# A change to a kernel

A Trainium2 kernel in raw Bass. Each change is traced through the code before it is run; then its result is given, and at the end why.

## The inputs

From the reference program:

~~~python
D_MODEL = 1024
BATCH = 1
SEQ = 2048
DEPTH = 1
DEC_BATCH = 8
DEC_SEQ = 1
PAST_LEN = 4096
PAGE_SIZE = 128
D_MIX = 2 * D_MODEL
D_ATTN = D_MIX // 2
D_SSD = D_MIX - D_ATTN
HEAD_DIM = 64
N_ATTN_HEADS = D_ATTN // HEAD_DIM
PATTERNS = ((128, 1), (512, 4), (2048, 16))
WINDOW_MAX = 2048
BLK = 128
N_BUCKETS = 32
MAX_DISTANCE = WINDOW_MAX
SSD_HEAD_DIM = 64
N_SSD_HEADS = D_SSD // SSD_HEAD_DIM
D_STATE = 128
N_GROUPS = 2
HEADS_PER_GROUP = N_SSD_HEADS // N_GROUPS
CONV_W = 4
CONV_DIM = D_SSD + 2 * N_GROUPS * D_STATE
CHUNK = 128
DT_MIN = 0.001
DT_MAX = 0.1
D_IN_PROJ = 4 * D_ATTN + D_SSD + CONV_DIM + N_SSD_HEADS
EPS = 1e-6
kernel_name = "hybrid_dilated_swa_ssd_step"
_drawn_inputs = setup_inputs
def setup_inputs(seed: int = 0) -> dict:
    key = jax.random.key(seed)
    ks = jax.random.split(key, 18)
    f32 = jnp.float32
    win_buf = min(WINDOW_MAX, PAST_LEN)
    def gain(k, n):
        return 1.0 + 0.02 * jax.random.normal(k, (DEPTH, n), f32)
    u = jax.random.uniform(ks[10], (DEPTH, N_SSD_HEADS), f32)
    dt0 = jnp.exp(u * (math.log(DT_MAX) - math.log(DT_MIN)) + math.log(DT_MIN))
    dt_bias = dt0 + jnp.log(-jnp.expm1(-dt0))
    return {
        "x_prompt": jax.random.normal(ks[0], (BATCH, SEQ, D_MODEL), f32),
        "x_sample": jax.random.normal(ks[1], (DEC_BATCH, DEC_SEQ, D_MODEL), f32),
        "cache_win_k": jax.random.normal(ks[2], (DEPTH, DEC_BATCH, win_buf, N_ATTN_HEADS, HEAD_DIM), f32),
        "cache_win_v": jax.random.normal(ks[3], (DEPTH, DEC_BATCH, win_buf, N_ATTN_HEADS, HEAD_DIM), f32),
        "state_conv": jax.random.normal(ks[4], (DEPTH, DEC_BATCH, CONV_W - 1, CONV_DIM), f32),
        "state_ssm": 0.5 * jax.random.normal(ks[5], (DEPTH, DEC_BATCH, N_SSD_HEADS, SSD_HEAD_DIM, D_STATE), f32),
        "norm_w": gain(ks[6], D_MODEL),
        "w_in": jax.random.normal(ks[7], (DEPTH, D_MODEL, D_IN_PROJ), f32) * D_MODEL ** -0.5,
        "q_norm_w": gain(ks[8], HEAD_DIM),
        "k_norm_w": gain(ks[9], HEAD_DIM),
        "rel_bias": 0.5 * jax.random.normal(ks[11], (N_BUCKETS, N_ATTN_HEADS), f32),
        "conv_w": jax.random.normal(ks[12], (DEPTH, CONV_W, CONV_DIM), f32) * CONV_W ** -0.5,
        "conv_b": 0.01 * jax.random.normal(ks[13], (DEPTH, CONV_DIM), f32),
        "dt_bias": dt_bias,
        "a_log": jnp.log(jax.random.uniform(ks[14], (DEPTH, N_SSD_HEADS), f32, 1.0, 16.0)),
        "d_skip": gain(ks[15], N_SSD_HEADS),
        "ssd_norm_w": gain(ks[16], D_SSD),
        "w_out": jax.random.normal(ks[17], (DEPTH, D_MIX, D_MODEL), f32) * D_MIX ** -0.5,
    }
def setup_inputs(seed=0):
    import zlib
    import numpy as np
    out = dict(_drawn_inputs(seed))
    spreads = {}
    factors = {'q_norm_w': 8.0, 'rel_bias': 2.922, 'conv_b': 3.1, 'd_skip': 8.0, 'ssd_norm_w': 4.983}
    for name, (base, spread) in spreads.items():
        noise = np.random.default_rng([zlib.crc32(name.encode()), seed]).standard_normal(out[name].shape)
        drawn = base * np.exp(spread * noise) if base else spread * noise
        out[name] = __import__('jax').numpy.asarray(drawn.astype(out[name].dtype))
    for name, factor in factors.items():
        out[name] = (out[name] * factor).astype(out[name].dtype)
    return out
~~~

## The kernel

This version passes the check below. Parts that the changes do not touch are left out, as marked.

~~~python
import math
from contextlib import ExitStack
import numpy as np
import concourse.bass as bass
from concourse import mybir
F32 = mybir.dt.float32
F32R = mybir.dt.float32r
ALU = mybir.AluOpType
ACTF = mybir.ActivationFunctionType
AX = mybir.AxisListType
P = 128
D = 1024
SEQ = 2048
NB = 8
TOK = SEQ + NB
TILES = SEQ // P
KT = D // P
H = 16
HD = 64
# ... lines 20 to 25 left out
DILATIONS = (1, 4, 16)
# ... lines 27 to 29 left out
SLAB = 256
SHIFTS = 3 * P
BIAS_AT = ((0, 2 * P), (2 * P, 2 * P), (4 * P, P))
BIAS_W = 5 * P
RING = 4
def with_axes(ap, axes, offset=0):
    return bass.AP(tensor=ap.tensor, offset=ap.offset + offset, ap=[list(ap.ap[0])] + [list(a) for a in axes])
def spread(ap, n):
    return bass.AP(tensor=ap.tensor, offset=ap.offset, ap=[list(a) for a in ap.ap] + [[0, n]])
def repeat(ap, n):
    return bass.AP(tensor=ap.tensor, offset=ap.offset, ap=[list(ap.ap[0]), [0, n]] + [list(a) for a in ap.ap[1:]])
def rows_of(ap, n):
    return bass.AP(tensor=ap.tensor, offset=ap.offset, ap=[[0, n]] + [list(a) for a in ap.ap])
class Chain:
    def __init__(self, engine, done):
        self.engine, self.done, self.base, self.count = engine, done, 0, 0
# ... lines 46 to 49 left out
def project(nc, io, scr):
    with ExitStack() as outer:
        def sb(ctx, name, shape, dt=F32):
            return ctx.enter_context(nc.sbuf_tensor(name, shape, dt))
# ... lines 54 to 60 left out
        def load_columns(pool, at, b, width=SLAB):
            pool.dma_start(w_raw[:, b, :, 0:width], w_cols[:, :, bass.ds(at, width)]).then_inc(w_loaded[b], 16)
# ... lines 63 to 68 left out
        with ExitStack() as ctx:
# ... lines 70 to 93 left out
            def _(sp):
# ... lines 95 to 98 left out
                def store_v1(n, b):
                    sp.wait_ge(v1_copied, n + 1)
                    sp.dma_start(io["v_out"][bass.ds(n * P, P), D - 2 * SLAB:D], v1_out[:, b, :]).then_inc(v1_stored[b], 16)
# ... lines 102 to 106 left out
                with sp.Fori(2, TILES // 2) as j:
                    for b in range(2):
                        sp.wait_ge(normed, 2 * j + b - 1)
                        sp.dma_start(xin[:, b, :], io["x_all"][bass.ds((2 * j + b) * P, P), :]).then_inc(x_loaded[b], 16)
                        store_v1(2 * j + b - 4, b)
                sp.wait_ge(normed, TILES - 1)
                sp.dma_start(xin[0:NB, 0, :], io["x_all"][SEQ:TOK, :]).then_inc(x_loaded[0], 16)
# ... lines 114 to 120 left out
            def _(act):
                def square(n, j, b, rows=P, first=False):
# ... lines 123 to 125 left out
                    act.activation(hn[0:rows, b, :], xin[0:rows, b, :], ACTF.Square,
                                   accum_out=ss[0:rows, b:b + 1]).then_inc(squared, 1)
                def take_hi(n, b, rows=P):
                    act.wait_ge(transposed, n + 1)
                    act.copy(hT_hi[:, :, bass.ds(n * P, rows)], hp[b][:, :, 0:rows]).then_inc(hi_done, 1)
                for b in range(2):
                    square(b, 0, b, first=True)
                def copy_v1(n, b, rows=P):
                    act.wait_ge(v1_done, n + 1)
                    act.wait_ge(v1_stored[b], 16 * (n // 2 + 1) if isinstance(n, int) else 8 * (n - b) + 16)
                    act.copy(v1_out[0:rows, b, :], v1_bank[b][0:rows, :]).then_inc(v1_copied, 1)
                take_hi(0, 0)
                for b in range(2):
                    act.wait_ge(w_loaded[b], 16)
                    act.copy(w_hi[:, b, :, :], w_raw[:, b, :, :]).then_inc(v1_high, 1)
# ... lines 141 to 143 left out
                with act.Fori(2, TILES // 2) as j:
                    for b in range(2):
# ... lines 146 to 150 left out
                        act.copy(v1_out[:, b, :], v1_bank[b][:, :]).then_inc(v1_copied, 1)
# ... lines 152 to 158 left out
                act.copy(w_hi[:, 0, :, :], w_raw[:, 0, :, :]).then_inc(first_high, 1)
                copy_v1(TILES, 0, NB)
            @block.gpsimd
            def _(pool):
# ... lines 163 to 166 left out
                def root(n, b, rows):
                    pool.wait_ge(meaned, n + 1)
                    pool.tensor_tensor(rstd[0:rows, b:b + 1], ms[0:rows, b:b + 1], mhalf[0:rows, :], ALU.pow).then_inc(rooted, 1)
# ... lines 170 to 179 left out
            def _(dve):
                def mean(n, b, rows=P):
                    dve.wait_ge(squared, n + 1)
                    dve.tensor_scalar(ms[0:rows, b:b + 1], ss[0:rows, b:b + 1], 1.0 / D, EPS, ALU.mult, ALU.add).then_inc(meaned, 1)
                def scale(n, b, rows=P):
                    dve.wait_ge(rooted, n + 1)
                    dve.scalar_tensor_tensor(out=hn[0:rows, b, :], in0=xin[0:rows, b, :], scalar=rstd[0:rows, b:b + 1],
                                             in1=norm_b[0:rows, :], op0=ALU.mult, op1=ALU.mult).then_inc(normed, 1)
                def take_lo(n, b, rows=P):
                    dve.wait_ge(hi_done, n + 1)
                    part = hT_hi[:, :, bass.ds(n * P, rows)]
                    dve.tensor_tensor(hT_lo[:, :, bass.ds(n * P, rows)], hp[b][:, :, 0:rows], part.bitcast(F32),
                                      ALU.subtract).then_inc(lo_done, 1)
# ... lines 193 to 196 left out
                for b in range(2):
                    dve.wait_ge(v1_high, b + 1)
                    dve.tensor_tensor(w_lo[:, b, :, :], w_raw[:, b, :, :], w_hi[:, b, :, :].bitcast(F32), ALU.subtract).then_inc(v1_split, 1)
# ... lines 200 to 211 left out
                dve.tensor_tensor(w_lo[:, 0, :, :], w_raw[:, 0, :, :], w_hi[:, 0, :, :].bitcast(F32), ALU.subtract).then_inc(first_split, 1)
# ... lines 213 to 243 left out
        with ExitStack() as ctx:
            stage = sb(ctx, "stage", [P, RING, SLAB])
# ... lines 246 to 257 left out
            cached_s = sb(ctx, "cached_s", [P, len(DILATIONS), P])
            banks = [ctx.enter_context(nc.psum_tensor(f"bank{r}", [P, 512], F32)) for r in range(RING)]
            bank_s = ctx.enter_context(nc.psum_tensor("bank_s", [P, SLAB], F32))
            tables = [ctx.enter_context(nc.psum_tensor(f"tab{p}", [P, 512], F32)) for p in range(3)]
            relb = sb(ctx, "relb", [BUCKETS + 1, H])
            xc_in = sb(ctx, "xc_in", [P, TAPS - 1 + SEQ])
            xc = sb(ctx, "xc", [P, SEQ])
# ... lines 265 to 279 left out
            staged = sem("staged")
            stored = [sem(f"stored{r}") for r in range(RING)]
            ident_in = sem("ident_in4")
# ... lines 283 to 288 stand in the diff
            cache_in = [sem(f"cache_in{i}") for i in range(3)]
            row_in, cache_used, cached_stored = sem("row_in"), sem("cache_used"), sem("cached_stored")
            conv_step = sem("conv_step")
# ... lines 292 to 300 left out
            qk_stage = xc[:, :].rearrange("p (n w) -> p n w", w=SLAB)
            qk_parts = xc_in[:, TAPS - 1:TAPS - 1 + SEQ].rearrange("p (x c w) -> p x c w", x=2, c=2)
            NP = len(DILATIONS)
# ... lines 304 to 309 stand in the diff
            TOK_SLABS = G0 // SLAB - 2
            CH_SLABS = (DT0 - G0) // SLAB
            PER = TILES
            GROUPS = SEQ // 512
            CPER = 2 * GROUPS
            ALL_TOK = TOK_SLABS * PER
            NORM = 2 * D // SLAB * PER
# ... lines 317 to 320 left out
            QK_GROUPS = NORM // RING
            @block.gpsimd
            def _(pool):
                def load(s, b, width=SLAB):
                    load_columns(pool, s * SLAB, b, width)
                def split(s, b, width=SLAB, k=None):
                    ks, n = (slice(0, KT), KT) if k is None else (slice(k, k + 1), 1)
                    done = s * KT + (KT if k is None else k + 1)
                    pool.tensor_tensor(w_hi[:, b, ks, 0:width], w_raw[:, b, ks, 0:width], with_axes(zero[:, :], [[0, n], [0, width]]),
                                       ALU.add).then_inc(w_high, n)
                    pool.wait_ge(w_high, done)
                    pool.tensor_tensor(w_lo[:, b, ks, 0:width], w_raw[:, b, ks, 0:width], w_hi[:, b, ks, 0:width].bitcast(F32),
                                       ALU.subtract).then_inc(w_split, n)
# ... lines 334 to 353 left out
                first = NORM // PER
                pool.wait_ge(s_done, first)
                pool.wait_ge(w_loaded[1], 16 * (first // 2 + 2))
                split(first + 1, 1)
                load(first + 3, 1)
# ... lines 359 to 361 left out
                with pool.Fori(first // 2, last) as j:
# ... lines 363 to 378 left out
            def _(pe):
                def sample_rows(s, b, width=SLAB):
                    pe.wait_ge(s_free, s + 1)
                    return product(pe, bank_s[0:NB, 0:width],
                                   lambda k: hT_hi[:, k, SEQ:TOK], lambda k: hT_lo[:, k, SEQ:TOK],
                                   lambda k: w_hi[:, b, k, 0:width], lambda k: w_lo[:, b, k, 0:width])
                def turn(u):
                    pe.wait_ge(staged, RING * (u + 1))
# ... lines 387 to 392 stand in the diff
                pe.wait_ge(ident_in, 16)
                for s in range(TOK_SLABS):
                    pe.wait_ge(w_split, KT * (s + 1))
                    for t in range(TILES):
# ... lines 397 to 406 left out
                        if t % RING == RING - 2 and 1 <= n // RING <= QK_GROUPS:
# ... lines 408 to 411 left out
                pe.wait_ge(qk_split, 2 * QK_GROUPS)
                for p in range(3):
                    pe.matmul(tables[p][0:H, 0:SHIFTS], relb[:, :], bucket_of[:, p, :], start=True, stop=True).then_inc(tab_made, 1)
# ... lines 415 to 434 left out
            def _(act):
                act.sem_inc(bank_free, RING)
                act.sem_inc(s_free, 1)
                def sample_out(s, width=SLAB):
                    act.wait_ge(s_done, s + 1)
                    act.wait_ge(s_stored, 16 * (s + 1))
                    act.copy(stage_s[0:NB, 0:width], bank_s[0:NB, 0:width]).then_inc(s_free, 1)
                def take_high(u):
                    for c in range(2):
                        act.wait_ge(qk_turned, 2 * u + c + 1)
# ... lines 445 to 456 stand in the diff
                with act.Fori(8, 12) as s:
                    with act.Fori(0, PER // RING) as u:
                        for r in range(RING):
                            n = s * PER + RING * u + r
                            act.wait_ge(mm_done, n + 1)
                            act.wait_ge(stored[r], 16 * (s * (PER // RING) + u + 1 - QK_GROUPS))
                            act.activation(stage[:, r, :], banks[r][:, 0:SLAB], ACTF.Silu).then_inc(bank_free, 1)
                    sample_out(s)
                with act.Fori(12, 14) as s:
                    with act.Fori(0, PER // RING) as u:
                        for r in range(RING):
                            n = s * PER + RING * u + r
                            act.wait_ge(mm_done, n + 1)
                            act.wait_ge(stored[r], 16 * (s * (PER // RING) + u + 1 - QK_GROUPS))
                            act.copy(stage[:, r, :], banks[r][:, 0:SLAB]).then_inc(bank_free, 1)
# ... lines 472 to 480 left out
                with act.Fori(0, CONV // SLAB) as s:
                    for c in range(2):
# ... lines 483 to 485 left out
                        for g in range(GROUPS):
                            n = ALL_TOK + G_TILES * GROUPS + m * GROUPS + g
                            act.wait_ge(mm_done, n + 1)
                            act.copy(xc_in[:, TAPS - 1 + g * 512:TAPS - 1 + (g + 1) * 512], banks[g][:, :]).then_inc(bank_free, 1)
# ... lines 490 to 493 left out
                for g in range(GROUPS):
                    act.wait_ge(mm_done, ALL + g + 1)
                    act.copy(xc[0:H, g * 512:(g + 1) * 512], banks[g][0:H, :]).then_inc(bank_free, 1)
                sample_out(N_SLABS, H)
            @block.vector
            def _(dve):
# ... lines 500 to 523 left out
                    if n - 2 * RING >= NORM // 2:
                        dve.wait_ge(k_stored[slot], 16 * ((n - NORM // 2) // (2 * RING)))
                    dve.tensor_tensor(heads4(qk_stage[:, slot, :]), heads4(scaled[:, :]), repeat(qkw[:, kind, :], 4), ALU.mult).then_inc(staged, 1)
# ... lines 527 to 540 stand in the diff
                    dve.wait_ge(qk_stored[c], 16 * QK_GROUPS)
                own = Chain(dve, dv)
                prod = squares[:, 0:2 * HD].rearrange("p (i e) -> p i e", e=HD)
# ... lines 544 to 560 left out
                for p in range(3):
                    dve.wait_ge(tab_made, p + 1)
                    dve.tensor_copy(bias_rows[:, p, :], tables[p][0:H, 0:SHIFTS]).then_inc(tab_copied, 1)
                with dve.Fori(0, CONV // P) as m:
                    dve.wait_ge(xc_stored, 16 * (G_TILES + m + 1))
                    dve.wait_ge(bank_free, RING + ALL_TOK - NORM + (G_TILES + m + 1) * GROUPS)
                    w = cw[:, bass.ds(m, 1), :].rearrange("p a t -> p (a t)")
                    dve.tensor_scalar(xc[:, :], xc_in[:, 0:SEQ], w[:, 0:1], cb[:, bass.ds(m, 1)], ALU.mult, ALU.add).then_inc(conv_step, 1)
                    for i in range(1, TAPS):
                        dve.wait_ge(conv_step, (TAPS - 1) * m + i)
                        dve.scalar_tensor_tensor(out=xc[:, :], in0=xc_in[:, i:i + SEQ], scalar=w[:, i:i + 1], in1=xc[:, :],
                                                 op0=ALU.mult, op1=ALU.add).then_inc(conv_step if i < TAPS - 1 else conv_sum, 1)
            @block.sync
            def _(sp):
# ... lines 575 to 586 left out
                def store_tables():
                    sp.wait_ge(tab_copied, 3)
                    sp.dma_start(scr["rows"].rearrange("h (d u) -> h d u", d=3), bias_rows).then_inc(tab_stored, 16)
                    sp.wait_ge(tab_stored, 16)
                    for p, (at, wide) in enumerate(BIAS_AT):
                        first = p * SHIFTS + P - 1 + 2 * P - wide
                        src = bass.AP(tensor=scr["rows"].tensor, offset=first, ap=[[3 * SHIFTS, H], [-1, P], [1, wide]])
                        sp.dma_start(scr["bias"].rearrange("(h q) n -> h q n", q=P)[:, :, at:at + wide], src).then_inc(tab_spread, 16)
                def sample_store(s, ahead, width=SLAB):
                    sp.wait_ge(s_free, s + 2)
                    sp.dma_start(scr["proj_s"][:, bass.ds(s * SLAB + ahead, width)], stage_s[0:NB, 0:width]).then_inc(s_stored, 16)
                def store_qk(u):
                    kind, slab, quad = u // (QK_GROUPS // 2), u // 4 % 4, u % 4
                    for c in range(2):
                        sp.wait_ge(qk_split, 2 * u + c + 1)
# ... lines 602 to 607 stand in the diff
                        if n >= NORM // 2:
                            sp.wait_ge(staged, n + 1)
                            sp.dma_start(io["k_out"][t * P:(t + 1) * P, s % 4 * SLAB:(s % 4 + 1) * SLAB],
# ... lines 611 to 616 stand in the diff
                for slot in range(2 * RING):
# ... lines 618 to 623 stand in the diff
                    sp.dma_start(qk_s[:, i, :], src).then_inc(qs_loaded, 16)
                def load_cached(i):
                    if i >= 3:
                        sp.wait_ge(cache_used, i - 2)
                    d = DILATIONS[i % NP]
                    row = io["cache_k"][i // NP, WIN - P * d, :]
                    sp.dma_start(slots_s[i % 3], bass.AP(tensor=row.tensor, offset=row.offset, ap=[[d * D, P], [1, D]])).then_inc(cache_in[i % 3], 16)
                def load_row(n):
# ... lines 632 to 634 left out
                    sp.dma_start(row_s, bass.AP(tensor=row.tensor, offset=row.offset, ap=[[0, P], [1, D]])).then_inc(row_in, 16)
# ... lines 636 to 654 left out
                for s, (dst, first) in [(8 + i, (scr["z"], 8)) for i in range(4)] + [(12 + i, (io["v_out"], 12)) for i in range(2)]:
                    for t in range(PER):
                        n = s * PER + t
                        sp.wait_ge(bank_free, RING + n + 1 - NORM)
                        sp.dma_start(dst[t * P:(t + 1) * P, (s - first) * SLAB:(s - first + 1) * SLAB], stage[:, t % RING, :]).then_inc(stored[t % RING], 16)
                        beside(n - NORM)
                    sample_store(s, (Z0 if first == 8 else V0) - first * SLAB)
                store_tables()
                with sp.Fori(0, D // SLAB) as s:
                    for c in range(2):
                        sp.wait_ge(bank_free, RING + ALL_TOK - NORM + (2 * s + c + 1) * GROUPS)
                        sp.dma_start(scr["gT"][bass.ds((2 * s + c) * P, P), :], xc[:, :]).then_inc(xc_stored, 16)
                    sample_store(TOK_SLABS + s, 2 * SLAB)
                with sp.Fori(0, CONV // SLAB) as s:
                    for c in range(2):
# ... lines 670 to 674 left out
                        sp.dma_start(scr["xcT"][bass.ds(m * P, P), :], xc[:, :]).then_inc(xc_stored, 16)
# ... lines 676 to 687 left out
    tiles, at = [], 0
# ... lines 689 to 705 left out
    for half in range(2):
# ... lines 707 to 730 left out
def attend(nc, io, scr):
    tiles, groups, width = attention_plan()
    NG = len(groups)
    NT = len(tiles)
    UNITS = NT // 2
    freed = []
    for n in range(UNITS):
        ends = tiles[2 * n + 2][3] if n < UNITS - 1 else width
        places = range(tiles[2 * n][3], ends, P)
        freed.append(1 + max(g for g, lot in enumerate(groups) if any(at in places for at in lot["blocks"])))
    units_at, placed = {}, 0
    for g in range(NG + 1):
        due = min(UNITS, -(-UNITS * (g + 1) // NG))
# ... lines 744 to 746 left out
        units_at[g] = tuple(range(placed, n if g < NG else UNITS))
# ... lines 748 to 753 left out
    order = [("score", 0, u) for u in range(UNITS)] + [("out", 0, 0)] + [("score", 1, u) for u in range(UNITS)] + [("in", 0, 0)]
    for h in range(H):
        for g in range(NG + 1):
# ... lines 757 to 760 left out
            if h + 2 < H:
                order += [("score", h + 2, u) for u in units_at[g]]
    place = {what: n for n, what in enumerate(order)}
    scores_end = [place["score", h, UNITS - 1] + 1 for h in range(H)]
    VW = HD + TILES * (P + 1) + HD
    with ExitStack() as ctx:
# ... lines 767 to 773 stand in the diff
        bias = sb("bias_sb", [P, 2, BIAS_W])
        score = sb("score", [P, 2, width])
        top = sb("top", [P, 2, NT])
# ... lines 777 to 783 left out
        acc = sb("acc", [P, 2, SEQ])
        recip = sb("recip", [P, SEQ])
        gate = sb("gate", [P, SEQ])
        den_in = sb("den_in", [P, 16])
        minus_one = sb("minus_one", [P, 16])
        front = [ctx.enter_context(nc.psum_tensor(f"front{b}", [P, 512], F32)) for b in range(2)]
        back = [ctx.enter_context(nc.psum_tensor(f"back{b}", [P, 512], F32)) for b in range(2)]
# ... lines 791 to 797 stand in the diff
        gate_loaded = sem("gate_loaded")
        front_ready = sem("front_ready")
        front_free = sem("front_free")
# ... lines 801 to 809 left out
        gated = sem("gated")
# ... lines 811 to 813 left out
        def v_src(p, j):
            d = DILATIONS[p]
            cols = io["v_out"][:, bass.ds(j * P, P)]
# ... lines 817 to 821 left out
        def load_v(eng, p, j):
            src = v_src(p, j)
            dst = v_in[:, p, HD:HD + TILES * (P + 1)].rearrange("i (t c) -> i t c", c=P + 1)[:, :, 0:P]
            if p == 1:
                for b in range(4):
                    eng.dma_start(dst[:, 4 * b:4 * b + 4, :], src[:, b, :, :]).then_inc(v_loaded[p], 16)
            else:
                eng.dma_start(dst, src).then_inc(v_loaded[p], 16)
        V_LOADS = (1, 4, 1)
        def o_rows(b):
            return slice(HD * (1 - b), HD * (2 - b))
        def token_order(ap_of_row, p):
            t, o = ap_of_row.tensor, ap_of_row.offset
# ... lines 835 to 841 left out
        def _(sp):
# ... lines 843 to 847 left out
            def tops_out(h, b):
                sp.wait_ge(front_free, 2 + scores_end[h])
# ... lines 850 to 852 left out
                sp.wait_ge(front_free, 3 + place["out", h, 0])
# ... lines 854 to 917 left out
            recip_back(m, 1)
            store(m, 1)
# ... lines 920 to 932 stand in the diff
                pool.tensor_tensor(acc[o_rows(b), b, :], acc[o_rows(b), b, :], gate[o_rows(b), :], ALU.mult).then_inc(gated, 1)
                pool.wait_ge(gated, h + 1)
            def invert(h):
                pool.wait_ge(den_moved, 64 * h + 32)
                pool.tensor_tensor(den_in[:, :], den_in[:, :], minus_one[:, :], ALU.pow).then_inc(recip_done, 1)
            def normalise(h, b):
# ... lines 939 to 954 stand in the diff
                if h >= 2 and h % 2 == 0:
                    pool.wait_ge(mixed, NG * h)
# ... lines 957 to 963 stand in the diff
                if h >= 1:
                    invert(h - 1)
# ... lines 966 to 973 stand in the diff
        @block.tensor
        def _(pe):
            def front_bank(n_before, b):
                pe.wait_ge(front_free, n_before + 1)
                return front[b]
# ... lines 979 to 992 stand in the diff
                            axes, first = [[d, 2 * P]], P * d * max(blk - 1, 0) + r
                        out = bank[:, 2 * P * s:2 * P * (s + 1)]
                        pe.matmul(out, lhs, with_axes(k_hi[:, b, 0:1], axes, first), start=True, stop=False)
                        last = pe.matmul(out, lhs, with_axes(k_lo[:, b, 0:1], axes, first), start=False, stop=True)
                    last.then_inc(front_ready, 1)
            def maxima_out(h):
                at = place["out", h, 0]
                pe.wait_ge(front_free, 2 + scores_end[h])
                bank = front_bank(at, at % 2)
                pe.transpose(bank[0:TILES, 0:P], top[:, h % 2, 32:48], ident[:, :]).then_inc(front_ready, 1)
            def maxima_in(h):
                at = place["in", h, 0]
                pe.wait_ge(ntop_loaded, 32 * (h + 1))
                bank = front_bank(at, at % 2)
                pe.transpose(bank[:, 0:TILES], ntop_t[:, :], ident[0:TILES, 0:TILES]).then_inc(front_ready, 1)
            def mix(h, b, pair, more=True):
                def turn_lot(g):
# ... lines 1010 to 1013 left out
                    for n, at in enumerate(lot["blocks"]):
                        last = pe.transpose(back[g % 2][:, n * P:(n + 1) * P], score[:, b, at:at + P], ident[:, :])
# ... lines 1016 to 1051 left out
        def _(dve):
            dve.sem_inc(front_free, 2)
            dve.sem_inc(o_out[0], 4)
            def scores(h, b, pair_use, units=range(UNITS), beside=None):
                if 0 in units:
                    dve.wait_ge(bias_loaded[b], 16 * (pair_use + 1))
                for u in units:
# ... lines 1059 to 1061 left out
                    dve.wait_ge(front_ready, place_at + 1)
                    dve.memset(tick[:, b, u:u + 1], 0.0)
                    for s in range(2):
                        n = 2 * u + s
                        p, r, blk, at, prev = tiles[n]
# ... lines 1067 to 1074 left out
            def maxima_out(h):
                at = place["out", h, 0]
                dve.wait_ge(front_ready, at + 1)
                dve.tensor_copy(top_t[:, :], front[at % 2][0:TILES, 0:P]).then_inc(front_free, 1)
            def maxima_in(h):
                at = place["in", h, 0]
                dve.wait_ge(front_ready, at + 1)
# ... lines 1082 to 1125 left out
        def _(act):
            def exps(h, b, which=range(NT)):
# ... lines 1128 to 1130 left out
                if early in which:
                    act.wait_ge(front_free, 3 + place["in", h, 0])
                for n in which:
                    p, r, blk, at, prev = tiles[n]
# ... lines 1135 to 1137 left out
            def mix(h, b):
                for g in range(NG + 1):
# ... lines 1140 to 1142 left out
                    if g % 2 == 1:
# ... lines 1144 to 1147 left out
                        act.copy(turned_p[:, g % 4, 0:n], back[1][:, 0:n]).then_inc(odd_out, 1)
                    if 2 <= g <= 5:
# ... lines 1150 to 1153 left out
                        dst = acc[:, b, :].rearrange("p (q r i) -> p r q i", r=16, i=32)[:, 4 * r:4 * r + 4, :, :]
                        act.copy(dst, obank[r][:, :].rearrange("p (r q i) -> p r q i", r=4, q=4)).then_inc(o_out[2], 1)
# ... lines 1156 to 1158 left out
def scan_a(nc, io, scr):
# ... lines 1160 to 1164 left out
    SLABS = 4
    with ExitStack() as ctx:
        def sb(name, shape, dt=F32):
            return ctx.enter_context(nc.sbuf_tensor(name, shape, dt))
# ... lines 1169 to 1207 left out
        acc = ctx.enter_context(nc.psum_tensor("acc_a", [P, HALF], F32))
        sem = lambda n: nc.alloc_semaphore(n)
# ... lines 1210 to 1222 left out
        gated, squared, meaned, rooted, normed = (
            sem("gated_s"), sem("squared_s"), sem("meaned_s"), sem("rooted_s"), sem("normed_s"))
# ... lines 1225 to 1234 left out
        slab = lambda k: cum_all[:, :, :, :].rearrange("p b h l -> p (b h l)")[:, (k % SLABS) * D:(k % SLABS + 1) * D]
# ... lines 1236 to 1297 left out
        def _(act):
            def load_w(k):
                if k >= SLABS:
                    act.wait_ge(w_split, k - SLABS + 1)
                act.dma_start(slab(k), io["w_out"][k * P:(k + 1) * P, :]).then_inc(w_in_[k % SLABS], 16)
            def high_w(k):
                act.wait_ge(w_in_[k % SLABS], 16 * (k // SLABS + 1))
                act.copy(w_hi[:, k, :], slab(k)).then_inc(w_high, 1)
            def high(t):
# ... lines 1307 to 1309 left out
                act.copy(m_hi[:, t % 2, :, :], m_raw[:, t % 2, :, :]).then_inc(m_high, 1)
# ... lines 1311 to 1326 left out
            def prepare(c):
# ... lines 1328 to 1331 left out
                act.copy(x_tok[:, :], XA[:, :]).then_inc(x_taken, 1)
                act.wait_ge(mx_ready, c + 1)
                act.copy(b_tok[:, b, :], MX[:, 0:G * P]).then_inc(b_taken, 1)
# ... lines 1335 to 1340 left out
            def take_out(c):
# ... lines 1342 to 1344 left out
                act.copy(out_t[:, :, :], OFF[:, :].rearrange("p (m t) -> p m t", t=P)).then_inc(u_taken, 1)
# ... lines 1346 to 1411 left out
        def _(dve):
            def low_w(k):
                dve.wait_ge(w_high, k + 1)
                dve.tensor_tensor(w_lo[:, k, :], slab(k), w_hi[:, k, :].bitcast(F32), ALU.subtract).then_inc(w_split, 1)
# ... lines 1416 to 1611 left out
def finish(nc, io, scr):
    BH = NB * H
    NP = len(DILATIONS)
    MK = 2 * D // P
    A_SLOTS, V_SLOTS = 4, 6
    W_SLOTS = V_SLOTS
    PARTS = 4
    ROWS = HD // PARTS
    with ExitStack() as ctx:
        def sb(name, shape, dt=F32):
            return ctx.enter_context(nc.sbuf_tensor(name, shape, dt))
# ... lines 1623 to 1632 left out
        S = sb("S_d", [P, NP, BH])
# ... lines 1634 to 1638 left out
        qk = sb("qk_d", [BH, 2, HD])
# ... lines 1640 to 1654 left out
        half, den = (sb(f"{n}_d", [BH, 2]) for n in ("half", "den"))
# ... lines 1656 to 1663 left out
        acc = [ctx.enter_context(nc.psum_tensor(f"acc{b}", [P, D], F32)) for b in range(2)]
# ... lines 1665 to 1668 left out
        sem = lambda n: nc.alloc_semaphore("f_" + n)
# ... lines 1670 to 1697 left out
        slab = lambda k: ring[:, A_SLOTS + k % W_SLOTS, :]
# ... lines 1699 to 1704 left out
        def part_of(first, width=HD):
# ... lines 1706 to 1708 left out
        def _(sp):
            def load(out, src):
                sp.dma_start(out, src).then_inc(loaded, 16)
            def load_w(k):
                if k >= W_SLOTS:
                    sp.wait_ge(w_split, k - W_SLOTS + 1)
                sp.dma_start(slab(k), io["w_out"][D + k * P:D + (k + 1) * P, :]).then_inc(w_in_[k % W_SLOTS], 16)
# ... lines 1716 to 1757 left out
            sp.dma_start(io["y_out"][SEQ:TOK, :], x_s[:, :]).then_inc(s_stored, 16)
# ... lines 1759 to 1764 left out
        def _(act):
            def load(out, src):
                act.dma_start(out, src).then_inc(also_loaded, 16)
            def high(t):
# ... lines 1769 to 1771 left out
                act.copy(m_hi[:, t % 2, :, :], m_raw[:, t % 2, :, :]).then_inc(m_high, 1)
            def high_w(k):
                act.wait_ge(w_in_[k % W_SLOTS], 16 * (k // W_SLOTS + 1))
                act.copy(w_hi[:, k, :], slab(k)).then_inc(w_high, 1)
# ... lines 1776 to 1807 left out
            act.copy(biased[:, :], bank_a[:, 0:NP * P + 1]).then_inc(near_out, 1)
# ... lines 1809 to 1818 left out
            act.copy(own_columns, bank_b[:, 0:NP * P].rearrange("j (d s h) -> j d s h", s=NB, h=H)).then_inc(prob_out, 1)
# ... lines 1820 to 1823 left out
            for t in range(10, TILES):
                high(t)
                if t == 15:
                    act.wait_ge(s_turned, 1)
                    act.copy(a_cols[:, :, :], ms_ps[:, 0:KT, :]).then_inc(s_high, 1)
                    act.copy(s_hi[:, :, :], ms_ps[:, KT:MK, :]).then_inc(s_high, 1)
        @block.gpsimd
        def _(pool):
            def load_v(i):
                if i >= V_SLOTS:
                    pool.wait_ge(v_used, i - V_SLOTS + 1)
                pool.dma_start(ring[:, A_SLOTS + i % V_SLOTS, :], cache_rows(io["cache_v"], i)).then_inc(v_in[i % V_SLOTS], 16)
# ... lines 1836 to 1848 left out
            pool.memset(half[:, :], -0.5).then_inc(half_set, 1)
# ... lines 1850 to 1855 left out
            pool.dma_start(bass.AP(tensor=scr["xc_s"].tensor, offset=0, ap=[[CONV, NB], [CW, H], [1, CW]]), taps[:, 0, :]).then_inc(xc_stored, 16)
            pool.wait_ge(xc_stored, 16)
            pool.dma_start(x_h[:, :], bass.AP(tensor=scr["xc_s"].tensor, offset=0, ap=[[CONV, NB], [HD, H], [1, HD]])).then_inc(xc_in, 16)
# ... lines 1859 to 1864 left out
            pool.dma_start(x_s[:, :], io["x_all"][SEQ:TOK, :]).then_inc(s_in, 16)
# ... lines 1866 to 1888 left out
            pool.dma_start(bass.AP(tensor=mixed.tensor, offset=0, ap=[[2 * D, NB], [HD, H], [1, HD]]), att[:, :]).then_inc(mixed_stored, 16)
            pool.wait_ge(u_mean, 1)
            pool.tensor_tensor(us[:, 2:3], us[:, 1:2], half[:, 0:1], ALU.pow).then_inc(u_root, 1)
            pool.wait_ge(u_norm, 1)
            pool.dma_start(bass.AP(tensor=mixed.tensor, offset=D, ap=[[2 * D, NB], [HD, H], [1, HD]]), y_h[:, :]).then_inc(mixed_stored, 16)
# ... lines 1894 to 1898 left out
        def _(dve):
            own = Chain(dve, dv)
            def low(t):
# ... lines 1902 to 1904 left out
                dve.tensor_tensor(m_lo[:, t % 2, :, :], m_raw[:, t % 2, :, :], m_hi[:, t % 2, :, :].bitcast(F32), ALU.subtract).then_inc(m_split, 1)
            def low_w(k):
                dve.wait_ge(w_high, k + 1)
                dve.tensor_tensor(w_lo[:, k, :], slab(k), w_hi[:, k, :].bitcast(F32), ALU.subtract).then_inc(w_split, 1)
# ... lines 1909 to 2042 left out
            dve.tensor_tensor(s_lo[:, :, :], ms_ps[:, KT:MK, :], s_hi[:, :, :].bitcast(F32), ALU.subtract).then_inc(s_split, 1)
# ... lines 2044 to 2048 left out
        def _(pe):
# ... lines 2050 to 2116 left out
            for n in range(D // 512):
                cols = slice(n * 512, (n + 1) * 512)
# ... lines 2119 to 2126 left out
def build(nc, io):
    scr = {name: nc.dram_tensor(name, shape, F32).ap() for name, shape in SCRATCH.items()}
    for stage in STAGES:
        with nc.cleanup_on_exit():
            stage(nc, io, scr)
            nc.all_engine_barrier()
# ... lines 2133 to 2138 stand in the diff
    "dtT": (H, SEQ),
    "proj_s": (NB, NPROJ),
    "rows": (H, 3 * SHIFTS),
    "bias": (H * P, BIAS_W),
    "tops": (3, SEQ),
    "ntop": (1, SEQ),
    "den": (2, SEQ),
    "cum": (TILES, H * P),
    "q_s": (NB * H, HD),
    "s_cache": (P, len(DILATIONS) * NB * H),
# ... lines 2149 to 2152 left out
    "y_part": (SEQ, D),
}
STAGES = [project, attend, scan_a, finish]
OUTPUTS = {
    "y_out": (TOK, D),
    "k_out": (SEQ, D),
    "v_out": (SEQ, D),
# ... lines 2160 to 2183 left out
    same = (pair[:, None] // H == pair[None, :] // H).astype(np.float32)
# ... lines 2185 to 2225 left out
~~~

## The check

Each version is built for the chip and then run in the instruction-level simulator with its race detector on. The run must end, and the outputs must be finite and agree with the reference within bounds. A version can fail by a data race, a semaphore race, a deadlock, NaN or inf, wrong values, a read of memory that it has not written, or a refusal by the build. The simulator fills memory that was never written with NaN and refuses most reads of bytes that still belong to an earlier tile.

## Change 1, to the kernel above

~~~diff
--- before.py
+++ after.py
@@ -283,6 +283,7 @@
             k_stored = [sem(f"k_stored{r}") for r in range(2 * RING)]
             qk_turned, qk_high, qk_split = sem("qk_turned"), sem("qk_high"), sem("qk_split")
             qk_stored = [sem(f"qk_stored{c}") for c in range(2)]
+            q4_high, q4_split, q4_stored = sem("q4_high"), sem("q4_split"), sem("q4_stored")
             mhalf_set = sem("mhalf4_set")
             qs_loaded, qs_mean, qs_root, qs_ready, qs_stored, dv = (
                 sem("qs_loaded"), sem("qs_mean"), sem("qs_root"), sem("qs_ready"), sem("qs_stored"), sem("sample_order"))
@@ -304,6 +305,9 @@
             CACHED = NB * NP
             row_s = xc[:, 0:D]
             slots_s = [xc[:, D:2 * D], xc_in[:, TAPS - 1:TAPS - 1 + D], xc_in[:, TAPS - 1 + D:TAPS - 1 + 2 * D]]
+            q4_parts = stage[:, :, :].rearrange("p a w -> p (a w)").rearrange("p (x w) -> p x w", x=2)
+            by_four = lambda ap: ap.rearrange("p (i r) -> p r i", r=4)
+            fours = lambda ap: ap.rearrange("p (r i) -> p r i", r=4)
             by_residue = lambda ap: ap.rearrange("p (i r) -> p r i", r=16)
             residues = lambda ap: ap.rearrange("p (r i) -> p r i", r=16)
             block = ctx.enter_context(nc.Block())
@@ -387,6 +391,8 @@
                     for c in range(2):
                         if u >= 1:
                             pe.wait_ge(qk_split, 2 * (u - 1) + c + 1)
+                        if 1 <= u <= QK_GROUPS // 2:
+                            pe.wait_ge(q4_split, 2 * (u - 1) + c + 1)
                         for t in range(RING):
                             last = pe.transpose(tables[c][:, t * P:(t + 1) * P], qk_stage[:, RING * (u % 2) + t, c * P:(c + 1) * P], ident4[:, :])
                         last.then_inc(qk_turned, 1)
@@ -445,12 +451,22 @@
                         if u >= 1:
                             act.wait_ge(qk_stored[c], 16 * u)
                         act.copy(qk_parts[:, 0, c, :].bitcast(F32R), tables[c][:, :]).then_inc(qk_high, 1)
+                        if c == 0 and u < QK_GROUPS // 2:
+                            take_high_by_four(u, c)
+                def take_high_by_four(u, c):
+                    if 2 * u + c >= 1:
+                        act.wait_ge(q4_stored, 32 * (2 * u + c))
+                    if c == 1:
+                        act.wait_ge(qk_split, 2 * u + 2)
+                    act.copy(fours(q4_parts[:, 0, :].bitcast(F32R)), by_four(tables[c][:, :])).then_inc(q4_high, 1)
                 for n in range(NORM):
                     act.wait_ge(mm_done, n + 1)
                     act.wait_ge(q_own, n + 1)
                     act.activation(squares[:, :], banks[n % RING][:, 0:SLAB], ACTF.Square).then_inc(q_sq, 1)
                     if n % RING == RING - 2 and n >= RING:
                         take_high(n // RING - 1)
+                    if n % RING == 0 and 1 <= n // RING - 1 <= QK_GROUPS // 2:
+                        take_high_by_four(n // RING - 2, 1)
                     if n % PER == PER - 1:
                         sample_out(n // PER)
                 take_high(QK_GROUPS - 1)
@@ -527,14 +543,24 @@
                 def take_low(u):
                     for c in range(2):
                         dve.wait_ge(qk_high, 2 * u + c + 1)
+                        if c == 0 and u < QK_GROUPS // 2:
+                            dve.wait_ge(q4_high, 2 * u + 1)
                         dve.tensor_tensor(qk_parts[:, 1, c, :].bitcast(F32R), tables[c][:, :], qk_parts[:, 0, c, :],
                                           ALU.subtract).then_inc(qk_split, 1)
+                        if c == 0 and u < QK_GROUPS // 2:
+                            take_low_by_four(u, c)
+                def take_low_by_four(u, c):
+                    dve.wait_ge(q4_high, 2 * u + c + 1)
+                    dve.tensor_tensor(fours(q4_parts[:, 1, :].bitcast(F32R)), by_four(tables[c][:, :]), fours(q4_parts[:, 0, :]),
+                                      ALU.subtract).then_inc(q4_split, 1)
                 for n in range(NORM):
                     mean(n)
                     if n >= 1:
                         scale(n - 1)
                     if n % RING == RING - 1 and n >= RING:
                         take_low(n // RING - 1)
+                    if n % RING == 1 and 1 <= n // RING - 1 <= QK_GROUPS // 2:
+                        take_low_by_four(n // RING - 2, 1)
                 scale(NORM - 1)
                 take_low(QK_GROUPS - 1)
                 for c in range(2):
@@ -602,6 +628,15 @@
                         dst = bass.AP(tensor=scr["qk"].tensor, offset=((2 * kind * D) + slab * SLAB + c * P) * SEQ + 512 * quad,
                                       ap=[[SEQ, P], [D * SEQ, 2], [1, 512]])
                         sp.dma_start(dst, qk_parts[:, :, c, :]).then_inc(qk_stored[c], 16)
+                        if c == 0 and u < QK_GROUPS // 2:
+                            store_by_four(u, c)
+                def store_by_four(u, c):
+                    slab, quad = u // 4, u % 4
+                    sp.wait_ge(q4_split, 2 * u + c + 1)
+                    for x in range(2):
+                        dst = bass.AP(tensor=scr["q4"].tensor, offset=(x * D + slab * SLAB + c * P) * SEQ + P * quad,
+                                      ap=[[SEQ, P], [512, 4], [1, P]])
+                        sp.dma_start(dst, fours(q4_parts[:, x, :])).then_inc(q4_stored, 16)
                 for s in range(QK_SLABS):
                     for t in range(PER):
                         n = s * PER + t
@@ -611,6 +646,8 @@
                                          qk_stage[:, n % (2 * RING), :]).then_inc(k_stored[n % (2 * RING)], 16)
                         if t % RING == RING - 1 and n >= RING:
                             store_qk(n // RING - 1)
+                        if t % RING == 1 and 1 <= n // RING - 1 <= QK_GROUPS // 2:
+                            store_by_four(n // RING - 2, 1)
                     sample_store(s, 0)
                 store_qk(QK_GROUPS - 1)
                 sp.wait_ge(qk_turned, 2 * QK_GROUPS)
@@ -618,6 +655,7 @@
                     sp.wait_ge(k_stored[slot], 16 * (NORM // 2 // (2 * RING)))
                 for c in range(2):
                     sp.wait_ge(qk_stored[c], 16 * QK_GROUPS)
+                sp.wait_ge(q4_stored, 32 * QK_GROUPS)
                 sp.wait_ge(s_stored, 16 * (QK_SLABS + 1))
                 for i, first in enumerate((Q0, K0)):
                     src = bass.AP(tensor=scr["proj_s"].tensor, offset=first, ap=[[NPROJ, NB], [HD, H], [1, HD]])
@@ -767,7 +805,7 @@
         def sb(name, shape, dt=F32):
             return ctx.enter_context(nc.sbuf_tensor(name, shape, dt))
         ident = sb("ident_a", [P, P])
-        q_st = sb("q_st", [P, 2, SEQ], F32R)
+        q_by = {p: sb(f"q_by{d}", [P, SEQ], F32R) for p, d in enumerate(DILATIONS)}
         k_hi = sb("k_hi", [P, 2, SEQ], F32R)
         k_lo = sb("k_lo", [P, 2, SEQ], F32R)
         v_in = sb("v_in", [P, 3, VW])
@@ -791,7 +829,8 @@
         obank = [ctx.enter_context(nc.psum_tensor(f"obank{b}", [P, 512], F32)) for b in range(4)]
         sem = lambda n: nc.alloc_semaphore(n)
         const_in = sem("const_in")
-        qk_loaded = [sem(f"qk_loaded{b}") for b in range(2)]
+        k_loaded = [sem(f"k_loaded{b}") for b in range(2)]
+        q_loaded, q4_loaded, q16_made = sem("q_loaded"), sem("q4_loaded"), sem("q16_made")
         v_loaded = [sem(f"v_loaded{p}") for p in range(3)]
         ones_set = sem("ones_set")
         bias_loaded = [sem(f"bias_loaded{b}") for b in range(2)]
@@ -920,13 +959,32 @@
             sp.wait_ge(stored, 16 * (H + 2))
         @block.gpsimd
         def _(pool):
-            def load_qk(h):
+            def head_rows(x, h, apart, of="qk"):
+                first = scr[of][x, h * HD:(h + 1) * HD, :]
+                return bass.AP(tensor=first.tensor, offset=first.offset, ap=[[SEQ, HD], [apart, 2], [1, SEQ]])
+            def unit_done(h, u):
+                return place["score", h, u] + 1
+            def load_k(h):
                 if h >= 2:
                     pool.wait_ge(front_ready, scores_end[h - 2])
-                for half in range(2):
-                    rows = slice(half * HD, (half + 1) * HD)
-                    for dst, x in ((q_st, half), (k_hi, 2), (k_lo, 3)):
-                        pool.dma_start(dst[rows, h % 2, :].bitcast(F32), scr["qk"][x, h * HD:(h + 1) * HD, :]).then_inc(qk_loaded[h % 2], 16)
+                for dst, x in ((k_hi, 2), (k_lo, 3)):
+                    pool.dma_start(dst[:, h % 2, :].bitcast(F32), head_rows(x, h, 0)).then_inc(k_loaded[h % 2], 16)
+            def load_q(h):
+                if h >= 1:
+                    pool.wait_ge(front_ready, scores_end[h - 1])
+                pool.dma_start(q_by[0][:, :].bitcast(F32), head_rows(0, h, D * SEQ)).then_inc(q_loaded, 16)
+            def load_q4(h):
+                if h >= 1:
+                    pool.wait_ge(q16_made, h)
+                    pool.wait_ge(front_ready, unit_done(h - 1, 2 * UNITS // 3 - 1))
+                pool.dma_start(q_by[1][:, :].bitcast(F32), head_rows(0, h, D * SEQ, "q4")).then_inc(q4_loaded, 16)
+            def make_q16(h):
+                pool.wait_ge(q4_loaded, 16 * (h + 1))
+                if h >= 1:
+                    pool.wait_ge(front_ready, unit_done(h - 1, UNITS // 3 - 1))
+                pool.tensor_copy(q_by[2][:, :].rearrange("p (m r j) -> p m r j", m=4, r=4),
+                                 q_by[1][:, :].bitcast(F32).rearrange("p (r j m) -> p m r j", r=4, m=4)).then_inc(q16_made, 1)
+                pool.wait_ge(q16_made, h + 1)
             def apply_gate(h, b, pair):
                 pool.wait_ge(o_out[0], 4 * h + 8)
                 pool.wait_ge(gate_loaded, 32 * (pair + 1))
@@ -939,16 +997,25 @@
                 pool.wait_ge(den_moved, 64 * h + 64)
                 pool.tensor_tensor(acc[o_rows(b), b, :], acc[o_rows(b), b, :], recip[o_rows(b), :], ALU.mult).then_inc(finished, 1)
                 pool.wait_ge(finished, h + 1)
-            for h in range(2):
-                load_qk(h)
+            load_q4(0)
+            load_k(0)
+            load_q(0)
+            load_k(1)
+            make_q16(0)
             pool.memset(v_in[:, :, 0:HD - 1], 0.0).then_inc(ones_set, 1)
             pool.memset(v_in[:, :, VW - HD:VW], 0.0).then_inc(ones_set, 1)
             pool.memset(with_axes(v_in[:, 0, 0:1], [[VW, 3], [P + 1, TILES + 1]], HD - 1), 1.0).then_inc(ones_set, 1)
             pool.memset(minus_one[:, :], -1.0).then_inc(ones_set, 1)
             pool.wait_ge(ones_set, 4)
-            for p in (2, 1, 0):
+            load_q4(1)
+            make_q16(1)
+            load_v(pool, 2, 0)
+            load_q(1)
+            for p in (1, 0):
                 load_v(pool, p, 0)
-            load_qk(2)
+            load_k(2)
+            load_q4(2)
+            make_q16(2)
             for h in range(H):
                 if h >= 1:
                     apply_gate(h - 1, (h - 1) % 2, (h - 1) // 2)
@@ -957,7 +1024,10 @@
                     load_v(pool, 0, h // 2)
                 if h + 3 < H:
                     pool.wait_ge(ntop_loaded, 32 * (h + 2))
-                    load_qk(h + 3)
+                if h + 2 < H:
+                    load_q(h + 2)
+                if h + 3 < H:
+                    load_k(h + 3)
                 if h % 2 == 1 and h + 1 < H:
                     pool.wait_ge(mixed, NG * h + 4)
                     load_v(pool, 2, (h + 1) // 2)
@@ -966,8 +1036,12 @@
                 if h % 2 == 1 and h + 1 < H:
                     pool.wait_ge(mixed, NG * h + 12)
                     load_v(pool, 1, (h + 1) // 2)
+                if h + 3 < H:
+                    load_q4(h + 3)
                 if h >= 1:
                     normalise(h - 1, (h - 1) % 2)
+                if h + 3 < H:
+                    make_q16(h + 3)
             apply_gate(H - 1, 1, H // 2 - 1)
             invert(H - 1)
             normalise(H - 1, 1)
@@ -979,14 +1053,20 @@
             def scores(h, units=range(UNITS)):
                 b = h % 2
                 if 0 in units:
-                    pe.wait_ge(qk_loaded[b], 96 * (h // 2 + 1))
+                    pe.wait_ge(k_loaded[b], 32 * (h // 2 + 1))
+                    pe.wait_ge(q16_made, h + 1)
+                if UNITS // 3 in units:
+                    pe.wait_ge(q4_loaded, 16 * (h + 1))
+                if 2 * UNITS // 3 in units:
+                    pe.wait_ge(q_loaded, 16 * (h + 1))
                 for u in units:
                     at = place["score", h, u]
                     bank = front_bank(at, at % 2)
                     for s in range(2):
                         p, r, blk, _, prev = tiles[2 * u + s]
                         d = DILATIONS[p]
-                        lhs = with_axes(q_st[:, b, 0:1], [[d, P]], P * d * blk + r)
+                        q_at = (P * blk, 4 * P * r + P * blk, P * r)[p]
+                        lhs = q_by[p][:, q_at:q_at + P]
                         if p == 2:
                             axes, first = [[1, 2], [16, P]], r - r % 2
                         else:
@@ -2133,6 +2213,7 @@
     return scr
 SCRATCH = {
     "qk": (4, D, SEQ),
+    "q4": (2, D, SEQ),
     "z": (SEQ, D),
     "gT": (D, SEQ),
     "xcT": (CONV, SEQ),
~~~

### Trace

1. The hunks in order.
- Semaphores `q4_high`, `q4_split`, `q4_stored`.
- `q4_parts`, a [P, 2, 512] view of `stage`, and the views `by_four` and `fours`.
- PE `turn`: waits on `q4_split`.
- ACT: `take_high_by_four`, reading `tables[c]` and writing half 0 of `q4_parts`.
- DVE: `take_low_by_four`, writing half 1.
- SP: `store_by_four` into DRAM `q4`, and a drain wait on `q4_stored`.
- attend: `q_st` becomes three `q_by` tiles; `qk_loaded` splits into `k_loaded`, `q_loaded`, `q4_loaded`, `q16_made`; pool loaders and their order change; PE waits and `q_at` change.
- SCRATCH gains `q4` (2, D, SEQ).

2. Counts. NORM = 8*16 = 128 and QK_GROUPS = 32, so q has u = 0..15. Each (u, c) gives one `q4_high`, one `q4_split` and two DMAs, 32 on `q4_stored`. The 32 pairs total 1024, which is `32 * QK_GROUPS`.

3. First trips. ACT n=6 runs take_high(0): c=0, by four (0,0), c=1. ACT n=8 runs by four (0,1), since n//4-1 = 1. DVE n=7 runs take_low(0) with (0,0) inside, and n=9 runs (0,1). SP stores (0,0) at n=7 and (0,1) at n=9. All three engines take (0,0), (0,1), (1,0), ... in one order, so each count names one event.

4. Can ACT and DVE read one PSUM bank together? The Trainium skill's PSUM page makes even read against read a collision. For c=0 DVE waits for both `qk_high` 2u+1 and `q4_high` 2u+1, so both ACT reads of `tables[0]` are over. For c=1 ACT waits for `qk_split` 2u+2 before its second read, and DVE's second read waits for `q4_high` 2u+2. PE's next transposes wait for both splits; at u=16 they want `q4_split` 31 and 32, the last ones. No overlap remains.

5. Reuse of `q4_parts` among q groups: ACT waits `q4_stored` >= 32*(2u+c), all earlier stores complete. DVE writes half 1 only after the following `q4_high`. SP reads after `q4_split`, which follows both halves. The two DMAs share a semaphore but only full totals are awaited.

6. Deadlock in project? Middle trip: ACT n=8 wants `q4_stored` 32, from SP n=7, from DVE n=7, which needs the ACT square of n=7, already issued. Where k_out adds waits: SP n=65 wants `staged` 66, made by scale(65) in DVE n=66, which needs ACT's square 66; that square precedes take_high(15), which wants `q4_stored` 960, from SP n=65. Last: ACT n=68 squares first, then wants 992 from SP n=67, which wants `staged` 68 from DVE n=68, needing only that square. PE turn(15) at n=66 wants `q4_split` 30 from DVE n=65. The chain moves.

7. Values: `by_four` puts token 512*quad + 4i + r at r*128+i; the store places it at 512r + 128*quad + i. That is position r*512 + (token-r)/4. Rows are slab*256 + c*128 + p. Pattern 1 reads 512r + 128*blk, which agrees. `make_q16` takes q4 position r*512+4j+m, token 16j+4m+r, to (4m+r)*128+j; pattern 2 reads P*r with r the residue of 16. Agrees.

8. `head_rows` has axes [64, 2, 2048] into a [128, 2048] tile, so partition 2i+x holds half x of row i, where before the halves were stacked. Does that break the product? K uses `apart` 0, so partitions 2i and 2i+1 both hold k row i. The contraction pairs hi_i and lo_i with k_i; the sum is the same. finish already moves a three-axis DRAM pattern into `x_h[:, :]`, so the form builds.

9. Legality and space. Pool touches only SBUF in `tensor_copy`; DVE has one PSUM input. attend grows by 8 KiB per partition. Known tiles, taking the score width as 3968+3584+2048 = 9600: ident 512, q_by 24576, k 32768, v_in 26304, bias 5120, score 76800, top 384, acc 16384, recip and gate 16384, den_in and minus_one 128, together 199360. A [P, 4, 512] `turned_p` would add 8192, giving 207552 against about 208 KiB. Lines 777 to 783 hide the remaining small tiles; no overflow is shown.

10. attend reuse. `load_q(h)` waits scores_end[h-1]; `load_q4(h)` waits `q16_made` h (the pool's own read over) and PE unit 15 of h-1; `make_q16(h)` waits PE unit 7 of h-1. PE waits `q16_made` at unit 0, `q4_loaded` at unit 8, `q_loaded` at unit 16. This fits pattern order 2, 1, 0 over thirds of 24 units; attention_plan is left out, but `top[..., 32:48]` and the V order 2, 1, 0 agree. `k_loaded` gets 32 per head, and load_k(h+2) waits for the scores that consumed head h.

11. Pool order as a deadlock? Prologue: load_q4(1) wants unit (0,15), load_q(1) wants scores 0, load_q4(2) wants unit (1,15); these need nothing later on pool. At loop h=0, load_q(2) follows `ntop_loaded` 64, while PE unit 16 of head 2 needs it. Units of h+2 reuse the score places of h, so unit 16, from block 44, cannot come before about group 11. The maxima of h+1 have places in lines 757 to 760, left out; that pool wait sits ahead of `mixed` NG*h+4, which suggests early groups. load_q4(h+3) wants unit (h+2,15), inside mix h, ahead of normalise(h-1), whose accumulator half is next written in mix h+1. Last trips: load_q4(15) at h=12, load_q(15) at h=13. No cycle is shown.

12. Handover of `stage`. ACT first overwrites it at s=8, waiting `stored[r]` >= 16*(32+0+1-32) = 16, an initial credit whose increment is left out. ACT itself has awaited `q4_stored` only to 992. SP awaits 1024 before the z stores. If the credit comes after that wait, the handover is ordered; if earlier, the last two DMAs, issued near n=69, have about 60 tiles of distance and the later same-queue stores. The printed lines do not decide.

13. Forecast: counts, layouts and bank order close. The riskiest new access is ACT's z write over `stage`, with residual doubt on a data race. A pass is the likelier outcome.

Verdict before the run: it passes the check (chance of passing: 66 in 100).

### Result

The version passed the check. It also gave the right result on a Trainium2 chip.

## Why change 1 passed

A near version failed with a data race:

~~~text
RaceCondition: Serialization hazard (Pool instruction with Q7 core 4 reading SBUF partitions 64-79 then Pool instruction with Q7 core 0 reading SBUF partitions 64-79): the earlier instruction is Pool instruction #370 and engine Pool is only synchronized with Pool instructions through #365 when the current instruction issues; two Q7 cores both reading, or both writing, the same 16 SBUF partitions at the same time can corrupt data and hang the Pool engine (seen on trn2 hardware). Make the Pool engine wait for the earlier instruction's completion before it issues the current one.
Earlier instruction:
[cut]
~~~

From that version to this one:

~~~diff
--- before.py
+++ after.py
@@ -985,4 +985,5 @@
                 pool.tensor_copy(q_by[2][:, :].rearrange("p (m r j) -> p m r j", m=4, r=4),
                                  q_by[1][:, :].bitcast(F32).rearrange("p (r j m) -> p m r j", r=4, m=4)).then_inc(q16_made, 1)
+                pool.wait_ge(q16_made, h + 1)
             def apply_gate(h, b, pair):
                 pool.wait_ge(o_out[0], 4 * h + 8)
~~~

The change adds a 128-partition Pool copy, `make_q16`, among Pool instructions that start at partition 64. `o_rows(0)` is `slice(64, 128)`, so in `apply_gate(0, 0, 0)` core 0 serves partitions 64-79, which core 4 serves in the copy. The rule comes from the near version's message: two Q7 cores both reading, or both writing, the same 16 partitions must be separated by a wait for the earlier instruction. The GPSIMD skill page agrees that consecutive Pool instructions are no barrier.

The line that differs, `pool.wait_ge(q16_made, h + 1)` at the end of `make_q16`, supplies that wait. Without it, `make_q16(3)` at the end of trip h=0 meets `apply_gate(0, 0, 0)` at the start of trip 1. The waits on `o_out[0]` and `gate_loaded` evidently do not carry the copy's completion. The printed part of the message gives only numbers, cores and partitions. That this one wait removes the fault points to the copy as the earlier instruction; `apply_gate(0, 0, 0)` is the likely later one. `make_q16(2)` is covered by `load_q4(3)`, which waits for `q16_made` 3.

The other tight place, `stage` rearranged as `q4_parts`, is held among the q groups by `act.wait_ge(q4_stored, 32 * (2 * u + c))`.

The trace in hindsight. The forecast was right. The trace never asked whether two Q7 cores share partitions: step 10 uses `q16_made` only for tile reuse and the handover to PE, and step 11 looks at the Pool order only for deadlock, so the new wait that decides was not tested. Steps 4 to 7 and 10 did decide the banks, the reuse of `q4_parts`, the layout and the `q_by` handover. Step 9 guessed the shape of `turned_p`, and steps 10 to 12 leaned on left-out lines. The result settles in the simulator the doubts about space, the Pool order and the handover of `stage`; the chip run gave the right result.

To carry over. When a change adds a full-width Pool instruction beside Pool instructions that start at another partition, check that Pool waits for the first one's completion before it issues the next, whether or not the data depend on each other.
